# A change to a kernel

A Trainium2 kernel in raw Bass. Each change is traced through the code before it is run; then its result is given, and at the end why.

## The inputs

From the reference program:

~~~python
D_MODEL = 2048
BATCH = 1
SEQ = 256
DEPTH = 1
GLA_HEADS = 4
GLA_KEY_DIM = D_MODEL // 2
GLA_VALUE_DIM = D_MODEL
GLA_HEAD_K = GLA_KEY_DIM // GLA_HEADS
GLA_HEAD_V = GLA_VALUE_DIM // GLA_HEADS
GK_RANK = 16
GATE_LOGIT_NORMALIZER = 16.0
CHUNK = 64
CONV_WIDTH = D_MODEL
CONV_K = 3
FFN_HIDDEN = ((8 * D_MODEL + 3 * 256 - 1) // (3 * 256)) * 256
EPS = 1e-6
IN_SPLITS = [
    GLA_KEY_DIM,
    GLA_KEY_DIM,
    GLA_VALUE_DIM,
    GLA_VALUE_DIM,
    GK_RANK,
    CONV_WIDTH,
    CONV_WIDTH,
    CONV_WIDTH,
    D_MODEL,
    D_MODEL,
]
IN_COLS = int(sum(IN_SPLITS))
SPLIT_IDX = [int(i) for i in np.cumsum(IN_SPLITS)[:-1]]
HYENA_WIDTH = 1024
CONV_WIDTH_2 = 3
FILTER_EMB_DIM = 33
FILTER_HIDDEN = 64
DECAY_TARGET = 1e-2
FAST_DECAY_PCT = 0.3
SLOW_DECAY_PCT = 1.5
DECAY_SHIFT = 0.05
N_HEADS = 8
QK_NOPE_DIM = 128
QK_ROPE_DIM = 64
V_HEAD_DIM = 128
Q_LORA_RANK = 512
KV_LORA_RANK = 256
ROPE_THETA = 10000.0
Q_BLOCK = 128
ATTN_WIDTH = N_HEADS * V_HEAD_DIM
def setup_inputs(seed=0):
    out = dict(first_inputs(seed))
    for name, value in second_inputs(seed + 1).items():
        if name != "x":
            out[name + "_2"] = value
    return out
def setup_inputs(seed=0):
    import zlib
    import numpy as np
    out = dict(_drawn_inputs(seed))
    spreads = {}
    factors = {'b_gk_up': 2.764,
     'gla_norm_w': 5.776,
     'ffn_norm_w': 2.753,
     'hyena_conv_b_2': 2.846,
     'filt_b1_2': 3.19,
     'filt_b2_2': 2.746,
     'ffn_conv_b_2': 4.978}
    for name, (base, spread) in spreads.items():
        noise = np.random.default_rng([zlib.crc32(name.encode()), seed]).standard_normal(out[name].shape)
        drawn = base * np.exp(spread * noise) if base else spread * noise
        out[name] = __import__('jax').numpy.asarray(drawn.astype(out[name].dtype))
    for name, factor in factors.items():
        out[name] = (out[name] * factor).astype(out[name].dtype)
    return out
~~~

## The kernel

This version passes the check below. Parts that the changes do not touch are left out, as marked.

~~~python
from contextlib import ExitStack, contextmanager
import numpy as np
import concourse.bass as bass
from concourse import mybir
F32 = mybir.dt.float32
F32R = mybir.dt.float32r
ALU = mybir.AluOpType
ACT = mybir.ActivationFunctionType
AX = mybir.AxisListType
P = 128
D = 2048
S = 256
DT = D // P
EPS = 1e-6
FF = 5632
FT = FF // P
GROUPS = 2
GT = FT // GROUPS
KD = GT // 2
RAW = 4
SPLIT = 2
HEADS = 4
DK = 256
DV = 512
CH = 64
NCH = S // CH
RANK = 16
VEC = {}
# ... lines 29 to 38 left out
NVEC = _at
U_QKV, N_QKV = 0, 33
U_CONV, N_CONV = 33, 64
U_OUT, N_OUT = 97, 32
U_WO = 129
U_FF1 = 145
FF_UNITS = 2 * GT + 2 * DT
U_V = 17
T_V = 17
T_CONV = T_V + 2 * HEADS
T_OUT = T_CONV + N_CONV
T_WO = T_OUT + N_OUT
T_FF1 = T_WO + DT
FF_TILES = 2 * GT + DT
class Steps:
    def __init__(self, engine, sem):
        self.engine, self.sem, self.n, self.run = engine, sem, 0, 0
    def __call__(self, instruction):
        instruction.then_inc(self.sem, 1)
        self.n += 1
        return instruction
    def wait(self):
        self.engine.wait_ge(self.sem, self.n + self.run)
    @contextmanager
    def loop(self, count, per, start=0):
        with self.engine.Fori(start, start + count) as i:
            first, self.run = self.n, i * per + -start * per if start else i * per
            yield i
            assert self.n - first == per, (self.n - first, per)
        self.n, self.run = first + count * per, 0
def k_blocks(u, run=0):
    if isinstance(run, int):
        u += run
    if u >= N_UNITS:
        return None
    if U_UK <= u < U_HY2:
        return 8
    if u >= U_FF2:
        inside = (u - U_FF2) % FF2_UNITS - 2 * GT
        return DT // 2 if inside >= 0 and inside % DOWN == DOWN - 1 else DT
    inside = u - U_FF1
    return KD if 0 <= inside < GROUPS * FF_UNITS and inside % FF_UNITS >= 2 * GT else DT
ROUNDER = 1.5 * 2.0 ** 23
TURN = (6.28125, float(np.float32(2 * np.pi - 6.28125)))
PI_BELOW = 3.1415925
GATE_NORM = 16.0
POOL_WO = 1 + 2 * DT
POOL_FF1 = POOL_WO + 2 + 4 * DT
HY = 1024
HT = HY // P
LQ, LKV = 512, 256
QT, KVT = LQ // P, LKV // P
NH = 8
ROPE = 64
QK_SCALE = (P + ROPE) ** -0.5
EMB, FILT = 33, 64
U_LAT = U_FF1 + GROUPS * FF_UNITS
U_HY = U_LAT + QT + KVT + 1
N_HY = 4
U_UQ = U_HY + N_HY
U_UK = U_UQ + 3
U_UV = U_UK + 2
# ... lines 101 to 103 left out
COLS = 4
DOWN = 6
FF2_UNITS = 2 * GT + COLS * DOWN
FF2_TILES = 2 * GT + 2 * COLS
N_UNITS = U_FF2 + GROUPS * FF2_UNITS
T_LAT = T_FF1 + GROUPS * FF_TILES
T_HY = T_LAT + QT + KVT + 1
T_UQ = T_HY + N_HY
T_UK = T_UQ + 12
T_UV = T_UK + 8
# ... lines 114 to 116 left out
V_LAT = 3 * DT + FT
V_MIX = V_LAT + DT
V_FF2 = V_MIX
G_FF2 = 2 * DT + 2 + FT
def build_program(nc, d, out):
    ctx = ExitStack()
    with ctx:
        base = -(-nc.sbuf_base // 32) * 32
        def at(name, offset, shape, dt=F32):
            return nc.alloc_sbuf_tensor_at(name, shape, dt, offset=base + offset)
        KB = 1024
# ... lines 128 to 134 left out
        tmp = at("tmp", misc + 2 * KB, [P, 4, S])
# ... lines 136 to 141 left out
        A = misc + 12 * KB
# ... lines 143 to 169 left out
        spare = at("spare", A + 83 * KB + 288, [P, 1])
        hid = at("hid", A, [P, GT, 2 * S], F32R)
        xh = at("xh", A, [P, 3 * HT, S])
        q_n = at("q_n", A + 24 * KB, [P, NH, S])
        q_p = at("q_p", A + 32 * KB, [P, NH // 2, S])
        k_p = at("k_p", A + 44 * KB, [P, 1, S])
        k_n = at("k_n", A + 36 * KB, [P, NH, S])
        v2 = at("v2", A + 45 * KB, [P, 2, NH * P])
        cq_s = at("cq_s", A + 53 * KB, [P, QT, 2 * S], F32R)
        ckv_s = at("ckv_s", A + 61 * KB, [P, KVT, 2 * S], F32R)
        lat = at("lat", A + 65 * KB, [P, QT + KVT, S])
        rope = at("rope", A + 71 * KB, [P, 2, S])
        rot = at("rot", A + 73 * KB, [P, P])
        rstd1 = at("rstd1", A + 73 * KB + 512, [P, S])
        B = A + 74 * KB + 512
        qh = at("qh", B, [P, 2, S])
        kh = at("kh", B + 2 * KB, [P, 2, S])
        vh = at("vh", B + 4 * KB, [P, 2, 2 * P])
        qph = at("qph", B + 6 * KB, [P, S])
        peak = at("peak", B + 7 * KB, [P, 2, 2])
        rows = at("rows", B + 7 * KB + 32, [P, 2, 2])
        XA = 80 * KB
        prob = at("prob", A + 63 * KB, [P, 2, 2, S])
        prob_t = at("prob_t", A + 67 * KB, [P, 2, 2, S])
        lat_r = at("lat_r", B + 6 * KB, [P, 2, S])
        w_f3 = at("w_f3", A + 53 * KB, [FILT, 2 * HY])
        f_in = at("f_in", A + 61 * KB, [EMB, S])
        w_f1 = at("w_f1", A + 62 * KB, [EMB, FILT])
        w_f2 = at("w_f2", A + 62 * KB + 256, [FILT, FILT])
        f_col = at("f_col", A + 62 * KB + 512, [P, 6])
        f_arg = at("f_arg", A + 71 * KB, [FILT, S])
        f_h = at("f_h", A + 72 * KB, [FILT, S])
        window = [at("window0", B, [P, HY]), at("window1", A + 63 * KB, [P, HY])]
        dft = at("dft", B + 4 * KB, [P, 2, 2, S])
        idft = at("idft", A + 48 * KB, [P, 2, 2, S])
        f_sum = at("f_sum", A + 32 * KB, [P, 2, HY])
        f_dif = at("f_dif", A + 40 * KB, [P, 2, HY])
        u_tok = at("u_tok", A + 32 * KB, [P, 2, HY])
        part = at("part", A + 40 * KB, [P, 4, 512])
        spec = at("spec", A + 53 * KB, [P, 2, 2, HY])
        mix_sq = at("mix_sq", B, [P, QT + KVT, S])
        h_tok = at("h_tok", 64 * KB, [P, COLS, 2, 512])
        x_attn = at("x_attn", A + 32 * KB, [P, HT, 2 * S], F32R)
# ... lines 213 to 232 left out
        USED_TOP = A + 83 * KB + 292
        assert base + USED_TOP <= nc.sbuf_usable_end, (base + USED_TOP, nc.sbuf_usable_end)
        acc = ctx.enter_context(nc.psum_tensor("acc", [P, 4, 512], F32))
        aux = ctx.enter_context(nc.psum_tensor("aux", [P, 4, 512], F32))
        def sem(name):
            return ctx.enter_context(nc.semaphore(name))
# ... lines 239 to 246 left out
        small_made = sem("small_made")
        acc_free = sem("acc_free")
# ... lines 249 to 257 left out
        dve_step = sem("dve_step")
# ... lines 259 to 265 left out
        masked = sem("masked")
        o_made = sem("o_made")
        o_squared = sem("o_squared")
        o_scale = sem("o_scale")
        o_read = sem("o_read")
        act_settled = sem("act_settled")
        pe_settled = sem("pe_settled")
        gkl_made = sem("gkl_made")
        gk_made = sem("gk_made")
        out_stored = sem("out_stored")
        rstd1_made = sem("rstd1_made")
        lat_f32 = sem("lat_f32")
        lat_squared = sem("lat_squared")
        lat_summed = sem("lat_summed")
        lat_norm = sem("lat_norm")
        lat_hi = sem("lat_hi")
        lat_lo = sem("lat_lo")
        tables_loaded = sem("tables_loaded")
        quarter_made = sem("quarter_made")
        rotated = sem("rotated")
        roped = sem("roped")
        head_q = sem("head_q")
        head_rot = sem("head_rot")
        head_v = sem("head_v")
        attn_scores = sem("attn_scores")
        attn_peak = sem("attn_peak")
        attn_exp = sem("attn_exp")
        attn_prob = sem("attn_prob")
        attn_turned = sem("attn_turned")
        attn_probt = sem("attn_probt")
        attn_out = sem("attn_out")
        attn_read = sem("attn_read")
        filt_loaded = sem("filt_loaded")
        win_loaded = [sem("win_loaded0"), sem("win_loaded1")]
        dft_loaded = sem("dft_loaded")
        filt_in = sem("filt_in")
        filt_arg = sem("filt_arg")
        filt_sin = sem("filt_sin")
        filt_made = sem("filt_made")
        filt_win = sem("filt_win")
        k_spec_made = sem("k_spec_made")
        k_copied = sem("k_copied")
        u_ready = sem("u_ready")
# ... lines 309 to 316 left out
        folded = sem("folded")
        row_turned = sem("row_turned")
        h_turned = sem("h_turned")
        h_read = sem("h_read")
# ... lines 321 to 353 left out
        def column(name, tile):
            return vec[:, bass.ds(VEC[name] + tile, 1)]
        def bank(t):
            return (t + 3) % 4
        def hyena_unit(n):
            u, t = (U_HY + n, T_HY + n) if n < N_HY else (U_HY2 + n - N_HY, T_HY2 + n - N_HY)
            return u, t, n + HT if n < 2 * HT else n - 2 * HT
        LATENTS = ((0, QT), (QT, QT + KVT))
        def next_unit(u, run):
            return isinstance(run, int) and U_FF2 <= u + run < U_FF2 + 2
        def hi_part(u, run):
            return next_hi[:, u + run - U_FF2] if next_unit(u, run) else w_hi[:, u % SPLIT]
        def lo_part(u, run):
            return next_lo[:, u + run - U_FF2] if next_unit(u, run) else w_lo[:, u % SPLIT]
        def made(u, run):
            if next_unit(u, run):
                return u + run
            return U_FF2 + 2 if isinstance(run, int) and u + run == U_FF2 - 1 else run + (u + 1)
        def consumed(u, run):
            if isinstance(run, int) and U_FF2 <= u + run < U_FF2 + 4:
                return (U_WO2 + 8, U_WO2 + 8, U_FF2 - 1, U_FF2)[u + run - U_FF2]
            return run + (u - 1)
# ... lines 376 to 379 left out
            def load_x(g):
                sp.dma_start(h[:, 4 * g:4 * g + 4], d["x"][:, 4 * g:4 * g + 4]).then_inc(x_loaded[g], 16)
            def unit(u, run, src, index, width):
                if u >= RAW:
                    sp.wait_ge(lo_made, made(u - RAW, run))
                sp.dma_start(raw[:, u % RAW, 0:width], src[index][:, 0:width]).then_inc(raw_loaded[u % RAW], 16)
            def load(u0, src, n, width):
                with sp.Fori(0, n // 4) as i:
                    for j in range(4):
                        unit(u0 + j, 4 * i, src, 4 * i + j, width)
# ... lines 390 to 450 left out
        def _(act):
# ... lines 452 to 457 left out
            def settle():
                act.sem_inc(act_settled, 1)
            def split(u, run=0):
                if k_blocks(u, run) is None:
                    return
                kt = k_blocks(u, run)
                act.wait_ge(raw_loaded[u % RAW], run * 4 + 16 * (u // RAW + 1))
                if u >= SPLIT:
                    act.wait_ge(hi_used, consumed(u, run))
                    if not next_unit(u, run):
                        act.wait_ge(lo_made, made(u - SPLIT, run))
                act.activation(hi_part(u, run)[:, 0:kt * P], raw[:, u % RAW, 0:kt * P], ACT.Copy).then_inc(hi_made, 1)
            def mixed(t, run, done, n=1):
                b = bank(t)
                act.wait_ge(lo_used, done)
                act.wait_ge(acc_free, run + (t + (3 if n == 1 else 4)))
                if n == 1:
                    act.activation(small[:, b % 2], acc[:, b, S:2 * S], ACT.Copy).then_inc(small_made, 1)
                else:
                    act.activation(small[:], acc[:, b:b + 2, S:2 * S], ACT.Copy).then_inc(small_made, 2)
            def prepare(function):
                step.wait()
                step(act.activation(spare[:], column("eps", 0), function))
            def root(number):
                act.wait_ge(var_made, number)
                act.activation(scale2[:], scale2[:], ACT.Sqrt).then_inc(std_made, 1)
# ... lines 484 to 577 left out
            for g in range(GROUPS):
# ... lines 579 to 601 left out
                u1, t1 = u0 + 2 * GT, t0 + 2 * GT
                def down(run, tiles):
                    for j in range(4):
                        split(u1 + 2 * j + 2, run)
                        split(u1 + 2 * j + 3, run)
                        mixed(t1 + j, tiles, run + (u1 + 2 * j + 2))
                        if g == GROUPS - 1:
                            act.wait_ge(op_f32, tiles + (3 * DT + FT + 1 + j))
                            settle()
                            act.activation(xa[:, bass.ds(tiles + j, 1), 0:S], tmp[:, 2], ACT.Copy).then_inc(op_hi, 1)
                with act.Fori(0, DT // 4 - 1) as i:
                    down(8 * i, 4 * i)
# ... lines 614 to 618 left out
            def h_evicted(g, b):
                act.wait_ge(h_turned, g + 1)
                if g == 0:
                    act.wait_ge(h_read, 1)
                for c in range(2):
                    last = act.activation(h_tok[:, g, c], aux[:, b + c], ACT.Copy, scale=r_h[:, c:c + 1])
                last.then_inc(h_read, 1)
            for j in range(U_HY - U_LAT):
# ... lines 627 to 629 left out
                if j == 4:
                    act.wait_ge(row_turned, 1)
                    act.activation(r_h[:], aux[:, 3, 0:S:P], ACT.Copy).then_inc(h_read, 1)
                if j in (4, 6):
# ... lines 634 to 637 left out
            def stage_heads(i):
                act.activation(qh[:], q_n[:, 2 * i:2 * i + 2], ACT.Copy).then_inc(head_q, 1)
                act.activation(kh[:], k_n[:, 2 * i:2 * i + 2], ACT.Copy).then_inc(head_q, 1)
            def mixer_part(s):
# ... lines 642 to 644 left out
                if s == 2:
                    for n, (a, b) in enumerate(LATENTS):
                        act.wait_ge(lat_norm, n + 1)
                        act.activation((cq_s if n == 0 else ckv_s)[:, :, 0:S], lat[:, a:b], ACT.Copy).then_inc(lat_hi, 1)
                if s == 4:
# ... lines 650 to 706 left out
            def hyena_high(a, b):
                for k in range(a, b):
                    act.activation(x_hyena[:, k, 0:S], xh[:, 2 * HT + k], ACT.Copy, scale=column("hyena_out_gain", k)).then_inc(hyena_hi, 1)
            def attn_branch(q):
                t = T_WO2 + 2 * q
                act.wait_ge(lo_used, U_WO2 + 2 * q + 2)
                act.wait_ge(attn_rstd, 1)
                for c in range(2):
                    act.activation(branch[:, q, c], acc[:, bank(t + c)], ACT.Copy, scale=r_attn[:, c:c + 1]).then_inc(acc_free, 1)
            def mix_square(q, c):
                act.wait_ge(acc_free, T_WO2 + 2 * q + c + 5)
                if q > COLS or c:
                    act.wait_ge(mix_squared, 2 * (q - COLS) + c)
                act.activation(squares[:], branch[:, q - COLS, c], ACT.Square, scale=D ** -0.5,
                               accum_out=s_mix[:, c, q - COLS:q - COLS + 1]).then_inc(mix_squared, 1)
            def root_of(made_, number, into, mean, done):
                act.wait_ge(made_, number)
                act.activation(into, mean, ACT.Sqrt, bias=column("eps", 0)).then_inc(done, 1)
# ... lines 725 to 752 left out
            def z_high(i):
                c, g = i // COLS, i % COLS
                act.wait_ge(z_turned, i + 1)
                for k in range(4):
                    last = act.activation(xa[:, 4 * g + k, c * P:(c + 1) * P], aux[:, i % 4, k * P:(k + 1) * P], ACT.Copy,
                                          scale=column("pre_ffn_gain", 4 * g + k))
                last.then_inc(z_hi, 1)
# ... lines 760 to 777 left out
            for g in range(GROUPS):
                u0, t0 = U_FF2 + g * FF2_UNITS, T_FF2 + g * FF2_TILES
                v0, g0 = V_FF2 + g * GT, G_FF2 + g * GT
                def gated(run, pairs, ahead=1, last=False):
                    for p in range(2):
                        u, t = u0 + 2 * p, t0 + 2 * p
# ... lines 784 to 797 left out
                with act.Fori(1 - g, GT // 2 - 1) as i:
                    gated(4 * i, 2 * i)
                gated(2 * GT - 4, GT - 2, last=True)
                u1, t1 = u0 + 2 * GT, t0 + 2 * GT
                def out_square(c, k):
                    act.wait_ge(out_added, 2 * c + k + 1)
                    if c or k:
                        act.wait_ge(out_squared, 2 * c + k)
                    act.activation(squares[:], ff_out[:, c, k], ACT.Square, scale=D ** -0.5,
                                   accum_out=s_out[:, k, c:c + 1]).then_inc(out_squared, 1)
# ... lines 808 to 823 left out
        @block.gpsimd
        def _(pool):
            def fold(tiles, made, number, order):
                into = tiles[:, 4 * order[0]:4 * order[0] + 4]
                for n, g in enumerate(order[1:]):
                    pool.wait_ge(made, n + 2)
                    if n:
                        pool.wait_ge(folded, number + n)
                    pool.tensor_tensor(into, into, tiles[:, 4 * g:4 * g + 4], ALU.add).then_inc(folded, 1)
            fold(sq_all, sums_made, 0, (0, 1, 2, 3))
            pool.memset(ssum[:], 0.0).then_inc(pool_step, 1)
            with pool.Fori(0, DT) as i:
                pool.wait_ge(h_new, i + 1)
                pool.wait_ge(pool_step, 2 * i + 1)
                pool.tensor_tensor(sq[:], h[:, bass.ds(i, 1)], h[:, bass.ds(i, 1)], ALU.mult).then_inc(pool_step, 1)
                pool.wait_ge(pool_step, 2 * i + 2)
                pool.tensor_tensor(ssum[:], ssum[:], sq[:], ALU.add).then_inc(pool_step, 1)
            pool.wait_ge(sums_done, 2)
            pool.memset(ssum[:], 0.0).then_inc(pool_step, 1)
            pool.memset(ssum2[:], 0.0).then_inc(pool_step, 1)
            with pool.Fori(0, DT) as i:
                for k, (total, tile) in enumerate(((ssum, tmp[:, 3]), (ssum2, h[:, bass.ds(i, 1)]))):
                    pool.wait_ge(h_new, 2 * i + (2 * DT + 1 + k))
                    pool.wait_ge(pool_step, 4 * i + (POOL_WO + 2 + 2 * k))
                    pool.tensor_tensor(sq[:], tile, tile, ALU.mult).then_inc(pool_step, 1)
                    pool.wait_ge(pool_step, 4 * i + (POOL_WO + 3 + 2 * k))
                    pool.tensor_tensor(total[:], total[:], sq[:], ALU.add).then_inc(pool_step, 1)
        @block.vector
        def _(dve):
            step = Steps(dve, dve_step)
            def split(u, run=0):
                if k_blocks(u, run) is None:
                    return
                kt = k_blocks(u, run)
                dve.wait_ge(hi_made, made(u, run))
                if u >= SPLIT:
                    dve.wait_ge(lo_used, consumed(u, run))
                dve.tensor_tensor(lo_part(u, run)[:, 0:kt * P], raw[:, u % RAW, 0:kt * P],
                                  hi_part(u, run)[:, 0:kt * P], ALU.subtract).then_inc(lo_made, 1)
            def total(t, run, n=1):
                b = bank(t)
                if step.n:
                    step.wait()
                dve.wait_ge(small_made, run + (t + n))
                if n == 1:
                    dve.tensor_tensor(tmp[:, b % 2], acc[:, b, 0:S], small[:, b % 2], ALU.add).then_inc(acc_free, 1)
                else:
                    dve.tensor_tensor(tmp[:, 0:2], acc[:, b:b + 2, 0:S], small[:], ALU.add).then_inc(acc_free, 2)
                dve.wait_ge(acc_free, run + (t + n + 4))
            rstd2 = rstd[:].rearrange("p (a s) -> p a s", a=1).broadcast_to([P, 2, S])
            def scaled_pair():
                step(dve.tensor_tensor(tmp[:, 0:2], tmp[:, 0:2], rstd2, ALU.mult))
                step.wait()
            def norm(sums, number, source, width):
                dve.wait_ge(sums_done, sums)
                dve.tensor_scalar(scale2[:], source, 1.0 / width, EPS, ALU.mult, ALU.add).then_inc(var_made, 1)
                dve.wait_ge(std_made, number)
            dve.engine_nop().then_inc(acc_free, 4)
            dve.wait_ge(vec_loaded, 16)
            def gained(g):
                dve.wait_ge(x_loaded[g], 16)
                for m in range(4 * g, 4 * g + 4):
                    dve.tensor_scalar(xf[:, m], h[:, m], column("mix_norm_w", m), None, ALU.mult).then_inc(op_f32, 1)
# ... lines 887 to 946 left out
            def q_k(j):
                total(j, 0)
                step.wait()
                step(dve.tensor_tensor(qkv[:, j - 1], tmp[:, bank(j) % 2], rstd[:], ALU.mult))
                split(j + 2)
# ... lines 952 to 964 left out
            def head_part(hd, slot, last):
                if slot == 1:
                    dve.wait_ge(scores_made, hd + 1)
                    dve.tensor_tensor(sc[:], aux[:, 2, 0:3 * P], mask_s[:], ALU.mult).then_inc(masked, 1)
                if slot == 3 and not last:
                    stage(hd + 1)
                if slot == 4:
                    dve.wait_ge(o_squared, 2 * hd + 2)
                    dve.tensor_scalar(o_var[:], o_sum[:], 1.0 / DV, EPS, ALU.mult, ALU.add).then_inc(var_made, 1)
                if slot == 5:
                    dve.wait_ge(std_made, hd + 2)
                    dve.reciprocal(o_rstd[:], o_var[:]).then_inc(o_scale, 1)
# ... lines 977 to 1006 left out
            with step.loop(HEADS - 1, 4 * 7 + 9) as hd:
                head(hd, False)
            head(HEADS - 1, True)
            dve.wait_ge(turned_read, HEADS + 1)
            with step.loop(DT // 2, 6) as i:
# ... lines 1012 to 1037 left out
            for g in range(GROUPS):
# ... lines 1039 to 1063 left out
                u1, t1 = u0 + 2 * GT, t0 + 2 * GT
                def down(run, tiles):
                    for j in range(4):
                        t, m = t1 + j, bass.ds(tiles + j, 1)
                        split(u1 + 2 * j + 2, run)
                        total(t, tiles)
                        if g < GROUPS - 1:
                            dve.tensor_tensor(h[:, m], h[:, m], tmp[:, bank(t) % 2], ALU.add).then_inc(h_new, 1)
                        else:
                            dve.wait_ge(pool_step, 4 * tiles + (POOL_WO - 1 + 4 * j))
                            dve.tensor_tensor(tmp[:, 3], h[:, m], tmp[:, bank(t) % 2], ALU.add).then_inc(h_new, 1)
                            dve.wait_ge(h_new, 2 * tiles + (2 * DT + 1 + 2 * j))
                            dve.tensor_scalar(h[:, m], tmp[:, 3], column("final_norm_w", tiles + j), None, ALU.mult).then_inc(h_new, 1)
                            dve.wait_ge(h_new, 2 * tiles + (2 * DT + 2 + 2 * j))
                            dve.tensor_scalar(tmp[:, 2], h[:, m], column("pre_mix_gain", tiles + j), None, ALU.mult).then_inc(op_f32, 1)
                            dve.wait_ge(op_hi, tiles + (3 * DT + FT + 1 + j))
                            dve.tensor_tensor(xa[:, m, S:2 * S], tmp[:, 2], xa[:, m, 0:S], ALU.subtract).then_inc(op_lo, 1)
                        split(u1 + 2 * j + 3, run)
# ... lines 1082 to 1084 left out
            def inverse_root(number, into):
                dve.wait_ge(std_made, number)
                step(dve.reciprocal(into[:], scale2[:]))
                step.wait()
# ... lines 1089 to 1101 left out
            for j in range(U_HY - U_LAT):
                total(T_LAT + j, 0)
                dst = lat[:, j] if j < QT + KVT else k_p[:, 0]
                dve.tensor_tensor(dst, tmp[:, bank(T_LAT + j) % 2], rstd[:], ALU.mult).then_inc(lat_f32, 1)
                dve.wait_ge(lat_f32, j + 1)
                if j >= 2:
                    split(U_LAT + j + 2)
            def latent_projections():
                t = T_UQ
                for u in range(U_UQ, U_UV):
                    for c in range(4):
                        n = t - T_UQ
                        dst = q_n[:, n] if n < 8 else q_p[:, n - 8] if n < 12 else k_n[:, n - 12]
                        dve.wait_ge(small_made, t + 1)
                        dve.tensor_tensor(dst, acc[:, bank(t), 0:S], small[:, bank(t) % 2], ALU.add).then_inc(acc_free, 1)
                        t += 1
                    split(u + 2)
                for u in range(U_UV, U_HY2):
                    split(u + 2)
                dve.wait_ge(small_made, T_HY2)
                dve.engine_nop().then_inc(acc_free, T_HY2 - T_UV)
            def rotary():
                dve.wait_ge(tables_loaded, 32)
                for n, x in enumerate((q_p, k_p)):
                    tiles = NH // 2 if n == 0 else 1
                    dve.wait_ge(rotated, n + 1)
                    turned = aux[:, 0:2].rearrange("p b (a s) -> p (b a) s", s=S) if n == 0 else aux[:, 2:3, 0:S]
                    cos, sin = (rope[:, a:a + 1].broadcast_to([P, tiles, S]) for a in range(2))
                    step.wait()
                    step(dve.tensor_tensor(tmp[:, 0:tiles], turned, sin, ALU.mult))
                    step(dve.tensor_tensor(x[:], x[:], cos, ALU.mult))
                    step.wait()
                    dve.tensor_tensor(x[:], x[:], tmp[:, 0:tiles], ALU.add).then_inc(roped, 1)
                    dve.wait_ge(roped, n + 1)
            def stage_rotary(i):
                dve.tensor_copy(qph[:], q_p[:, i]).then_inc(head_rot, 1)
            def stage_values(i):
                dve.tensor_copy(vh[:], v2[:, :, 2 * P * i:2 * P * (i + 1)]).then_inc(head_v, 1)
            def read_heads(i):
                dve.wait_ge(attn_out, 2 * i + 2)
                dve.tensor_copy(q_n[:, 2 * i:2 * i + 2], aux[:, 3]).then_inc(attn_read, 2)
            def softmax(i):
                for e in range(2):
                    dve.wait_ge(attn_scores, 2 * i + (e + 1))
                    step(dve.tensor_reduce(peak[:, e], aux[:, e].rearrange("p (c s) -> p c s", c=2), AX.X, ALU.max))
                    step.wait()
                    dve.tensor_scalar(peak[:, e], peak[:, e], -QK_SCALE, None, ALU.mult).then_inc(attn_peak, 1)
                if i:
                    read_heads(i - 1)
                    stage_values(i)
                for e in range(2):
                    dve.wait_ge(attn_exp, 4 * i + (2 * e + 2))
                    step(dve.reciprocal(rows[:, e], rows[:, e]))
                    step.wait()
                    step(dve.tensor_scalar(prob[:, e, 0], prob[:, e, 0], rows[:, e, 0:1], None, ALU.mult))
# ... lines 1157 to 1173 left out
            def windowed(c):
                dve.wait_ge(filt_made, c + 1)
                dve.wait_ge(win_loaded[c], 16)
                step.wait()
                step(dve.tensor_tensor(f_sum[:, c], aux[:, 0:2], window[c][:], ALU.mult))
                step(dve.scalar_tensor_tensor(tmp[:], aux[:, 2:4], f_col[:, 4 + c:5 + c], window[c][:], ALU.mult, ALU.mult))
                step.wait()
                step(dve.tensor_tensor(f_dif[:, c], f_sum[:, c], tmp[:], ALU.subtract))
                step.wait()
                dve.tensor_tensor(f_sum[:, c], f_sum[:, c], tmp[:], ALU.add).then_inc(filt_win, 1)
                dve.wait_ge(filt_win, c + 1)
# ... lines 1185 to 1197 left out
            def convolved(c):
                dve.wait_ge(conv_made, c // 2 * 2 + 2)
                y = xh[:, 2 * HT + c]
                dve.scalar_tensor_tensor(y, y, column("hyena_bias", c), aux[:, c // 2, c % 2 * S:(c % 2 + 1) * S],
                                         ALU.mult, ALU.add).then_inc(conv_biased, 1)
            def gated_conv(a, b):
                step.wait()
                y = xh[:, 2 * HT + a:2 * HT + b]
                dve.tensor_tensor(y, y, xh[:, a:b], ALU.mult).then_inc(conv_done, 1)
            def mixer_part(s):
# ... lines 1208 to 1213 left out
                if s == 1:
                    step.wait()
                    for n, (a, b) in enumerate(LATENTS):
                        for k in range(a, b):
                            gain = column("kv_norm_gain" if n else "q_norm_gain", k - a)
                            last = dve.scalar_tensor_tensor(lat[:, k], lat[:, k], gain, lat_r[:, n], ALU.mult, ALU.mult)
                            if k < b - 1:
                                step(last)
                        last.then_inc(lat_norm, 1)
                if s == 2:
                    for n, (a, b) in enumerate(LATENTS):
                        dst = ckv_s if n else cq_s
                        dve.wait_ge(lat_hi, n + 1)
                        step.wait()
                        dve.tensor_tensor(dst[:, :, S:2 * S], lat[:, a:b], dst[:, :, 0:S], ALU.subtract).then_inc(lat_lo, 1)
                if s == 4:
                    rotary()
# ... lines 1231 to 1281 left out
            def folded_squares(sq_tiles, made_, done):
                dve.wait_ge(made_, 1)
                for n in (4, 2):
                    step(dve.tensor_tensor(sq_tiles[:, 0:n], sq_tiles[:, 0:n], sq_tiles[:, n:2 * n], ALU.add))
                    step.wait()
                dve.tensor_tensor(sq_tiles[:, 0], sq_tiles[:, 0], sq_tiles[:, 1], ALU.add).then_inc(done, 1)
            def hyena_low(a, b):
                for k in range(a, b):
                    dve.wait_ge(hyena_hi, k + 1)
                    dve.scalar_tensor_tensor(x_hyena[:, k, S:2 * S], xh[:, 2 * HT + k], column("hyena_out_gain", k), x_hyena[:, k, 0:S],
                                             ALU.mult, ALU.subtract).then_inc(hyena_lo, 1)
# ... lines 1293 to 1307 left out
            def hyena_branch(q, c):
                t, b = T_WO2 + 2 * q + c, branch[:, q - COLS, c]
                if q == 2 * COLS - 1 and c == 0:
                    dve.wait_ge(half_done, 1)
                else:
                    dve.wait_ge(lo_used, U_WO2 + 2 * q + 2)
                if q == COLS and c == 0:
                    step.wait()
                    dve.wait_ge(acc_free, T_WO2 + 2 * COLS + 4)
                dve.scalar_tensor_tensor(b, acc[:, bank(t)], r_hyena[:, c:c + 1], b, ALU.mult, ALU.add).then_inc(acc_free, 1)
            def branch_gain(q, c):
                g = q - COLS
                dve.wait_ge(row_loaded, 16)
                dve.wait_ge(mix_squared, 2 * g + c + 1)
                step(dve.tensor_tensor(branch[:, g, c], branch[:, g, c], post_row[:, g * 512:(g + 1) * 512], ALU.mult))
            def mix_sum(c):
                dve.wait_ge(mix_squared, 2 * COLS - 1 + c)
                dve.tensor_reduce(r_mix[:, c:c + 1], s_mix[:, c], AX.X, ALU.add).then_inc(mix_mean, 1)
            def mix_rstd(c):
                dve.wait_ge(mix_root, c + 1)
                step(dve.reciprocal(r_mix[:, c:c + 1], r_mix[:, c:c + 1]))
            def residual(i):
                c, g = i // COLS, i % COLS
                step.wait()
                dve.scalar_tensor_tensor(h_tok[:, g, c], branch[:, g, c], r_mix[:, c:c + 1], h_tok[:, g, c], ALU.mult, ALU.add)\
                   .then_inc(z_made, 1)
            def z_low(i):
                c, g = i // COLS, i % COLS
                dve.wait_ge(z_hi, i + 1)
                for k in range(4):
                    dve.scalar_tensor_tensor(xa[:, 4 * g + k, S + c * P:S + (c + 1) * P], aux[:, i % 4, k * P:(k + 1) * P],
                                             column("pre_ffn_gain", 4 * g + k), xa[:, 4 * g + k, c * P:(c + 1) * P],
                                             ALU.mult, ALU.subtract).then_inc(z_lo, 1)
# ... lines 1341 to 1426 left out
                def out_sum(c, k):
                    if c == COLS - 1 and k == 0:
                        dve.wait_ge(last_half, 1)
                    else:
                        dve.wait_ge(lo_used, u1 + DOWN * (c + 1))
                    dve.tensor_tensor(ff_out[:, c, k], ff_out[:, c, k], acc[:, bank(t1 + 2 * c + k)], ALU.add).then_inc(out_added, 1)
                def out_gain(c, k):
                    if c == 0 and k == 0:
                        dve.wait_ge(row_loaded, 32)
                    dve.wait_ge(out_squared, 2 * c + k + 1)
                    step(dve.tensor_tensor(ff_out[:, c, k], ff_out[:, c, k], last_row[:, c * 512:(c + 1) * 512], ALU.mult))
                def out_rstd(k):
                    dve.wait_ge(out_squared, 2 * COLS - 1 + k)
                    dve.tensor_reduce(r_out[:, k:k + 1], s_out[:, k], AX.X, ALU.add).then_inc(out_mean, 1)
                    dve.wait_ge(out_root, k + 1)
                    step(dve.reciprocal(r_out[:, k:k + 1], r_out[:, k:k + 1]))
                def finished(c, k):
                    step.wait()
                    dve.scalar_tensor_tensor(h_tok[:, c, k], ff_out[:, c, k], r_out[:, k:k + 1], h_tok[:, c, k], ALU.mult, ALU.add)\
                       .then_inc(fin_made, 1)
# ... lines 1447 to 1468 left out
        def _(pe):
            def high(u, run, bnk, x, kt, k0=0, first=True, ready=None):
                pe.wait_ge(hi_made, made(u, run))
                for k in range(kt):
                    if ready and k in ready:
                        pe.wait_ge(op_lo, ready[k])
                    last = pe.matmul(acc[:, bnk], w_hi[:, u % SPLIT, k * P:(k + 1) * P], x[:, k0 + k],
                                     start=first and k == 0, stop=False)
                last.then_inc(hi_used, 1)
            def low(u, run, bnk, x, kt, k0=0, final=True):
                pe.wait_ge(lo_made, run + (u + 1))
                for k in range(kt):
                    last = pe.matmul(acc[:, bnk, S:2 * S], w_lo[:, u % SPLIT, k * P:(k + 1) * P], x[:, k0 + k, 0:S],
                                     start=False, stop=final and k == kt - 1)
                last.then_inc(lo_used, 1)
            def unit(u, run, t, trun, x, ready=None):
                pe.wait_ge(acc_free, trun + (t + 1))
                high(u, run, bank(t), x, DT, ready=ready)
                low(u, run, bank(t), x, DT)
            def first_two(u, t, x, v0, groups):
                for start, end in groups:
                    pe.wait_ge(op_lo, v0 + end)
                    for j in range(2):
# ... lines 1492 to 1504 left out
                        if end == DT:
                            last.then_inc(lo_used, 1)
            def by_tokens(u, t, x, k0, n, first, final, tokens=(0, 1), release=True, ready=None):
                pe.wait_ge(hi_made, made(u, 0))
                for k in range(n):
# ... lines 1510 to 1526 left out
            SINGLES = ((0, 12), (12, 14), (14, 15), (15, 16))
            def settle():
                pe.sem_inc(pe_settled, 1)
            def late(v0):
                return {0: v0 + 12, 12: v0 + 13, 13: v0 + 14, 14: v0 + 15, 15: v0 + 16}
            def column_sums(dst, tiles):
                for k, tile in enumerate(tiles):
                    last = pe.matmul(dst, ones[:], tile, start=(k == 0), stop=(k == len(tiles) - 1))
                return last
# ... lines 1536 to 1552 left out
            def values(run, trun, g):
                t = T_V + 2 * g
                pe.wait_ge(acc_free, trun + (t + 2))
                for m in range(4):
# ... lines 1557 to 1566 left out
                    for k in range(4):
                        for c in range(2):
                            last = pe.matmul(acc[:, bank(t + c)], xa[:, 4 * m + k, c * P:(c + 1) * P],
                                             w_lo[:, u % SPLIT, k * DV:(k + 1) * DV], start=False, stop=(m == 3 and k == 3))
                    last.then_inc(lo_used, 1)
            pe.wait_ge(gate_in, 1)
# ... lines 1573 to 1578 left out
            def head_part(hd, slot):
# ... lines 1580 to 1594 left out
                if slot == 2:
                    pe.wait_ge(masked, hd + 1)
                    settle()
                    v = [v_tok[:, bass.ds(hd, 1), c] for c in range(2)]
                    pe.matmul(aux[:, 0], sc[:, 0:P], v[0], start=True, stop=True)
                    pe.matmul(aux[:, 1], sc[:, P:2 * P], v[0], start=True, stop=False)
                    pe.matmul(aux[:, 1], sc[:, 2 * P:3 * P], v[1], start=False, stop=True).then_inc(o_made, 1)
                if slot == 7:
                    pe.wait_ge(o_read, 2 * hd + 2)
# ... lines 1604 to 1623 left out
            for g in range(GROUPS):
                u0, t0 = U_FF1 + g * FF_UNITS, T_FF1 + g * FF_TILES
                if g == 0:
                    for j in range(4):
                        unit(u0 + j, 0, t0 + j, 0, xa, ready=late(2 * DT) if j == 0 else None)
                        if j == 0:
                            pe.wait_ge(pool_step, POOL_WO)
                            pe.matmul(aux[:, 0, 0:S], ones[:], ssum[:], start=True, stop=True).then_inc(sums_done, 1)
                first = 1 if g == 0 else 0
                with pe.Fori(first, GT // 2) as i:
# ... lines 1634 to 1644 left out
            def turn_h(g, b):
                for c in range(2):
                    for k in range(4):
                        last = pe.transpose(aux[:, b + c, k * P:(k + 1) * P], h[:, 4 * g + k, c * P:(c + 1) * P], ident[:])
                last.then_inc(h_turned, 1)
            for j in range(U_HY - U_LAT):
# ... lines 1651 to 1655 left out
                if j == 3:
                    pe.wait_ge(rstd1_made, 1)
                    pe.wait_ge(var_made, HEADS + 4)
                    for c in range(2):
                        last = pe.transpose(aux[:, 3, c * P:(c + 1) * P], rstd1[:, c * P:(c + 1) * P], ident[:])
                    last.then_inc(row_turned, 1)
                    turn_h(0, 0)
                if j == 5:
                    pe.wait_ge(h_read, 1)
                    turn_h(1, 2)
            def latent_projections():
                t = T_UQ
                for u in range(U_UQ, U_UV):
# ... lines 1669 to 1671 left out
                    for c in range(4):
                        pe.wait_ge(acc_free, t + c + 1)
                        for k in range(kt):
                            w = slice(k * 512 + c * P, k * 512 + (c + 1) * P)
                            last = pe.matmul(acc[:, bank(t + c)], w_hi[:, u % SPLIT, w], x[:, k], start=(k == 0), stop=False)
                    last.then_inc(hi_used, 1)
                    pe.wait_ge(lo_made, u + 1)
                    for c in range(4):
                        for k in range(kt):
                            w = slice(k * 512 + c * P, k * 512 + (c + 1) * P)
                            last = pe.matmul(acc[:, bank(t + c), S:2 * S], w_lo[:, u % SPLIT, w], x[:, k, 0:S],
                                             start=False, stop=(k == kt - 1))
                        last.then_inc(lo_used if c == 3 else quarter_made, 1)
                    t += 4
                for u in range(U_UV, U_HY2):
                    pe.wait_ge(acc_free, t + 2)
                    pe.wait_ge(hi_made, u + 1)
                    for c in range(2):
                        for k in range(KVT):
                            for half in range(2):
                                x = ckv_s[:, k, half * S + c * P:half * S + (c + 1) * P]
                                last = pe.matmul(acc[:, bank(t + c)], x, w_hi[:, u % SPLIT, k * 512:(k + 1) * 512],
                                                 start=(k == 0 and half == 0), stop=False)
                    last.then_inc(hi_used, 1)
                    pe.wait_ge(lo_made, u + 1)
                    for c in range(2):
                        for k in range(KVT):
                            last = pe.matmul(acc[:, bank(t + c)], ckv_s[:, k, c * P:(c + 1) * P],
                                             w_lo[:, u % SPLIT, k * 512:(k + 1) * 512], start=False, stop=(k == KVT - 1))
                    last.then_inc(lo_used, 1)
                    t += 2
            def rotation():
                pe.wait_ge(tables_loaded, 32)
                pe.wait_ge(acc_free, T_UK + 4)
                pe.wait_ge(lat_f32, QT + KVT + 1)
                for k in range(NH // 2):
                    last = pe.matmul(aux[:, k // 2, k % 2 * S:(k % 2 + 1) * S], rot[:], q_p[:, k], start=True, stop=True)
                last.then_inc(rotated, 1)
                pe.matmul(aux[:, 2, 0:S], rot[:], k_p[:, 0], start=True, stop=True).then_inc(rotated, 1)
            def scores(i):
                pe.wait_ge(roped, 2)
                pe.wait_ge(head_q, 2 * i + 2)
                pe.wait_ge(head_rot, i + 1)
                if i >= 2:
                    pe.wait_ge(filt_arg, i - 1)
                for e in range(2):
                    for c in range(2):
                        dst = aux[:, e, c * S:(c + 1) * S]
                        q, r = slice(c * P, (c + 1) * P), slice(e * ROPE, (e + 1) * ROPE)
                        pe.matmul(dst, qh[:, e, q], kh[:, e], start=True, stop=False)
                        last = pe.matmul(dst, qph[r, q], k_p[r, 0], start=False, stop=True)
                    last.then_inc(attn_scores, 1)
            def turn_probabilities(i):
                for e in range(2):
                    pe.wait_ge(attn_prob, 2 * i + (e + 1))
                    for c in range(2):
                        for k in range(2):
                            last = pe.transpose(aux[:, 2 - 2 * e, k * S + c * P:k * S + (c + 1) * P],
                                                prob[:, e, c, k * P:(k + 1) * P], ident[:])
                    last.then_inc(attn_turned, 1)
            def weighted_values(i):
                pe.wait_ge(head_v, i + 1)
                if i:
                    pe.wait_ge(attn_read, 2 * i)
                for e in range(2):
                    pe.wait_ge(attn_probt, 2 * i + (e + 1))
                    for k in range(2):
                        last = pe.matmul(aux[:, 3, e * S:(e + 1) * S], vh[:, k, e * P:(e + 1) * P], prob_t[:, e, k],
                                         start=(k == 0), stop=(k == 1))
                    last.then_inc(attn_out, 1)
            def spectrum(n, inputs, made):
                f, cols = slice(n // 2 * P, (n // 2 + 1) * P), slice(n % 2 * 512, n % 2 * 512 + 512)
                for table, x in enumerate(inputs):
                    for c in range(2):
                        last = pe.matmul(aux[:, n % 2 * 2 + table], dft[:, table, c, f], x[:, c, cols], start=(c == 0), stop=(c == 1))
                last.then_inc(made, 1)
            def mixer_part(s):
# ... lines 1749 to 1765 left out
                if s == 8:
                    pe.wait_ge(filt_loaded, 5 * 16)
                    pe.matmul(aux[0:FILT, 1, 0:S], w_f1[:], f_in[:], start=True, stop=True).then_inc(filt_in, 1)
                if s == 10:
                    pe.wait_ge(filt_sin, 1)
                    pe.matmul(aux[0:FILT, 1, 0:S], w_f2[:], f_h[:], start=True, stop=True).then_inc(filt_in, 1)
                if s in (14, 15):
                    c = s - 14
# ... lines 1774 to 1778 left out
                    for n in range(4):
                        last = pe.matmul(aux[:, n], f_h[:, c * P:(c + 1) * P], w_f3[:, n * 512:(n + 1) * 512], start=True, stop=True)
                    last.then_inc(filt_made, 1)
                if s in (16, 17):
# ... lines 1783 to 1812 left out
            for n in range(3 * HT):
# ... lines 1814 to 1816 left out
                if n == N_HY - 1:
                    latent_projections()
            def token_sums(dst, tile, ready, done):
                pe.wait_ge(ready, 1)
                for c in range(2):
                    last = pe.matmul(dst[:, c:c + 1], tile[:, c * P:(c + 1) * P], ones[:, 0:1], start=True, stop=True)
                last.then_inc(done, 1)
            for q in range(2 * COLS):
# ... lines 1825 to 1829 left out
                if q < 2 * COLS - 1:
                    by_tokens(u, t, x, 0, 4, True, False, ready=ready[0])
                    by_tokens(u + 1, t, x, 4, 4, False, True, ready=ready[1])
                if q == 0:
                    pe.wait_ge(conv_biased, HT)
# ... lines 1835 to 1837 left out
            def turn_z(i):
                c, g = i // COLS, i % COLS
                pe.wait_ge(z_made, i + 1)
                if i >= 4:
                    pe.wait_ge(z_lo, 4 * (i - 4) + 4)
                for k in range(4):
                    last = pe.transpose(aux[:, i % 4, k * P:(k + 1) * P], h_tok[:, g, c, k * P:(k + 1) * P], ident[:])
                last.then_inc(z_turned, 1)
            u, t = U_WO2 + 14, T_WO2 + 14
            by_tokens(u, t, x_hyena, 0, 4, True, False, tokens=(0,), release=False)
            by_tokens(u + 1, t, x_hyena, 4, 4, False, True, tokens=(0,), release=False).then_inc(half_done, 1)
            by_tokens(u, t, x_hyena, 0, 4, True, False, tokens=(1,))
            turn_z(0)
            by_tokens(u + 1, t, x_hyena, 4, 4, False, True, tokens=(1,))
            def first_part(i):
                c, g = i // COLS, i % COLS
                pe.wait_ge(z_lo, 4 * i + 4)
                for j in range(2):
                    u = U_FF2 + j
                    dst = acc[:, bank(T_FF2 + j)].rearrange("p (a s) -> p a s", a=2)
                    if i == 0:
                        pe.wait_ge(acc_free, T_FF2 + j + 1)
                        pe.wait_ge(hi_made, made(u, 0))
                    for k in range(4 * g, 4 * g + 4):
                        x = xa[:, k].rearrange("p (a s) -> p a s", a=2)[:, :, c * P:(c + 1) * P]
                        last = pe.matmul(dst[:, :, c * P:(c + 1) * P], hi_part(u, 0)[:, k * P:(k + 1) * P], x, start=(k == 0), stop=False)
                    if i == 2 * COLS - 1:
                        last.then_inc(hi_used, 1)
                    if i == 0:
                        pe.wait_ge(lo_made, made(u, 0))
                    for k in range(4 * g, 4 * g + 4):
                        last = pe.matmul(dst[:, 1, c * P:(c + 1) * P], lo_part(u, 0)[:, k * P:(k + 1) * P], xa[:, k, c * P:(c + 1) * P],
                                         start=False, stop=(k == DT - 1))
                    if i == 2 * COLS - 1:
# ... lines 1872 to 1906 left out
def _layout(i):
    f = np.ascontiguousarray
    def blocks(w, cols=P):
        k, c = w.shape
        w = w.reshape(k // P, P, c // cols, cols).transpose(2, 1, 0, 3)
        return f(w).reshape(c // cols, P, k // P * cols)
    def columns(*vs):
        return [v.reshape(-1, P).T for v in vs]
    def halves(w):
        w = w.reshape(GROUPS, 2, KD, P, DT, P).transpose(0, 4, 1, 3, 2, 5)
        return f(w).reshape(GROUPS, 2 * DT, P, KD * P)
    def paired(w):
        w = blocks(w)
        return f(np.stack([w[:FT], w[FT:]], 1)).reshape(GROUPS, 2 * GT, P, D)
# ... lines 1921 to 1938 left out
    ang = np.tile(ang, (1, 4)).T
# ... lines 1940 to 1990 left out
def kernel(**inputs):
# ... lines 1992 to 1995 left out
    for name, a in _layout({n: np.asarray(v) for n, v in inputs.items()}).items():
        a = np.ascontiguousarray(a)
        arrays[f"in_{name}"] = a
        aps[name] = nc.dram_tensor(f"in_{name}", a.shape, mybir.dt.from_np(a.dtype), kind="ExternalInput").ap()
    out = nc.dram_tensor("out", (2, P, D), F32, kind="ExternalOutput").ap()
# ... lines 2001 to 2004 left out
~~~

## The check

Each version is built for the chip and then run in the instruction-level simulator with its race detector on. The run must end, and the outputs must be finite and agree with the reference within bounds. A version can fail by a data race, a semaphore race, a deadlock, NaN or inf, wrong values, a read of memory that it has not written, or a refusal by the build. The simulator fills memory that was never written with NaN and refuses most reads of bytes that still belong to an earlier tile.

## Change 1, to the kernel above

~~~diff
--- before.py
+++ after.py
@@ -188,6 +188,7 @@
         qph = at("qph", B + 6 * KB, [P, S])
         peak = at("peak", B + 7 * KB, [P, 2, 2])
         rows = at("rows", B + 7 * KB + 32, [P, 2, 2])
+        k_pad = [at("k_pad0", A + 73 * KB + 512, [P, S]), at("k_pad1", B + 7 * KB + 256, [P, S])]
         XA = 80 * KB
         prob = at("prob", A + 63 * KB, [P, 2, 2, S])
         prob_t = at("prob_t", A + 67 * KB, [P, 2, 2, S])
@@ -284,6 +285,7 @@
         quarter_made = sem("quarter_made")
         rotated = sem("rotated")
         roped = sem("roped")
+        pad_cleared = sem("pad_cleared")
         head_q = sem("head_q")
         head_rot = sem("head_rot")
         head_v = sem("head_v")
@@ -848,6 +850,10 @@
                     pool.tensor_tensor(sq[:], tile, tile, ALU.mult).then_inc(pool_step, 1)
                     pool.wait_ge(pool_step, 4 * i + (POOL_WO + 3 + 2 * k))
                     pool.tensor_tensor(total[:], total[:], sq[:], ALU.add).then_inc(pool_step, 1)
+            pool.wait_ge(row_turned, 1)
+            pool.wait_ge(lat_norm, 2)
+            pool.memset(k_pad[0][ROPE:P], 0.0).then_inc(pad_cleared, 1)
+            pool.memset(k_pad[1][0:ROPE], 0.0).then_inc(pad_cleared, 1)
         @block.vector
         def _(dve):
             step = Steps(dve, dve_step)
@@ -1131,8 +1137,12 @@
                     step(dve.tensor_tensor(tmp[:, 0:tiles], turned, sin, ALU.mult))
                     step(dve.tensor_tensor(x[:], x[:], cos, ALU.mult))
                     step.wait()
-                    dve.tensor_tensor(x[:], x[:], tmp[:, 0:tiles], ALU.add).then_inc(roped, 1)
-                    dve.wait_ge(roped, n + 1)
+                    if n == 0:
+                        dve.tensor_tensor(x[:], x[:], tmp[:, 0:tiles], ALU.add).then_inc(roped, 1)
+                        dve.wait_ge(roped, 1)
+                    for e in range(2 if n else 0):
+                        r = slice(e * ROPE, (e + 1) * ROPE)
+                        dve.tensor_tensor(k_pad[e][r], x[r, 0], tmp[r, 0], ALU.add).then_inc(roped, 1)
             def stage_rotary(i):
                 dve.tensor_copy(qph[:], q_p[:, i]).then_inc(head_rot, 1)
             def stage_values(i):
@@ -1709,7 +1719,8 @@
                 last.then_inc(rotated, 1)
                 pe.matmul(aux[:, 2, 0:S], rot[:], k_p[:, 0], start=True, stop=True).then_inc(rotated, 1)
             def scores(i):
-                pe.wait_ge(roped, 2)
+                pe.wait_ge(roped, 3)
+                pe.wait_ge(pad_cleared, 2)
                 pe.wait_ge(head_q, 2 * i + 2)
                 pe.wait_ge(head_rot, i + 1)
                 if i >= 2:
@@ -1717,9 +1728,9 @@
                 for e in range(2):
                     for c in range(2):
                         dst = aux[:, e, c * S:(c + 1) * S]
-                        q, r = slice(c * P, (c + 1) * P), slice(e * ROPE, (e + 1) * ROPE)
+                        q = slice(c * P, (c + 1) * P)
                         pe.matmul(dst, qh[:, e, q], kh[:, e], start=True, stop=False)
-                        last = pe.matmul(dst, qph[r, q], k_p[r, 0], start=False, stop=True)
+                        last = pe.matmul(dst, qph[:, q], k_pad[e][:], start=False, stop=True)
                     last.then_inc(attn_scores, 1)
             def turn_probabilities(i):
                 for e in range(2):
~~~

### Trace

1. The diff, hunk by hunk.
 - New `k_pad`: two [P, S] F32 tensors, at A+73 KB+512 and B+7 KB+256.
 - New semaphore `pad_cleared`.
 - Pool tail: waits on `row_turned` 1 and `lat_norm` 2, then two half-partition memsets.
 - `rotary`: for n=0 the add and wait stay; for n=1 two half adds go into `k_pad[e]`, and the wait `roped` n+1 goes away.
 - `scores` waits: `roped` 3 and `pad_cleared` 2.
 - `scores` matmul: full-height `qph[:, q]` against `k_pad[e][:]`.

2. Bytes of `k_pad[0]`. [P, 256] F32 is 1024 bytes a partition, so it covers A+73.5 KB to A+74.5 KB. That is exactly `rstd1`, and B starts where it ends. `rot` ends at A+73.5 KB, `f_h` at 73 KB, `lat` at 71 KB, `spec` at 69 KB. Does anything still need `rstd1`? The printed reader is PE at j == 3: `pe.transpose(aux[:, 3, ...], rstd1[...])`, whose last one increments `row_turned`. Pool waits for `row_turned` 1. DVE writes rows 0:64 only in `rotary` after `rotated` 2, a PE increment issued well after the transposes; the Trainium skill's TensorE page says matmuls start and complete in program order. Both overwrites therefore follow the read.

3. Bytes of `k_pad[1]`. With B = A+74.5 KB it covers A+81.75 KB to A+82.75 KB. `peak` (16 bytes at B+7 KB) and `rows` (16 bytes at +32) end at B+7 KB+48, below +256. `qph` ends at B+7 KB. `spare` at A+83 KB+288 is above, and `USED_TOP` is unchanged.
 Overlaps among the printed tensors: `lat_r` (B+6 to B+8 KB) and `dft` (B+4 to B+8 KB). `mix_sq` ends at B+6 KB, `window0` at B+4 KB. These bytes, and the last 256 bytes, from B+8 KB, may also hold tensors from omitted lines; those lines are not printed.

4. Is `lat_r` dead when Pool clears? The printed reads are `dve.scalar_tensor_tensor(lat[:, k], lat[:, k], gain, lat_r[:, n], ...)`: k=0..3 for n=0, k=4,5 for n=1. `last.then_inc(lat_norm, 1)` runs for k=3 and k=5, so the count ends at 2. Pool waits for 2, and the DVE queue is strict FIFO, so k=4 is behind it as well. DVE's own later write follows `lat_hi` 2, which ACT raises only after `lat_norm` 2. No read of `lat_r` remains open.

5. Could the `dft` load land on `k_pad[1]` while PE still reads it? The load's waits are in omitted lines. The old tenants bound them, though. `rows` lies in `dft`'s last kilobyte (table 1, c=1), the same one `k_pad[1]` overlaps. The last use of `rows` is in softmax(3), after `attn_scores` has reached 8, which PE increments after its last `k_pad` read. A load that is safe for `rows` is safe here.

6. Semaphore counts. `roped`: 1 from n=0, then e=0 makes 2 and e=1 makes 3. PE waits for 3. The remaining `dve.wait_ge(roped, 1)` is met by the n=0 add. `pad_cleared`: exactly two increments, both Pool, and PE waits for 2. Any omitted wait for `roped` 2 would now be met after the e=0 add, later than every read of `rope` and of `aux[:, 2]`, which are earlier steps.

7. Can the new Pool waits hang? Pool reaches them after its second loop over DT, which ends with the second FF1 down projection. `row_turned` comes from PE at j=3 of the latents, `lat_norm` from DVE at s == 1. Printed code gives neither a dependence on `pad_cleared`; only `scores` waits for it, afterwards. No cycle.

8. Every byte PE reads in the new matmul must be written. `k_pad[0]`: rows 64:128 memset, rows 0:64 DVE. `k_pad[1]`: rows 0:64 memset, rows 64:128 DVE. Together 128 rows × 256 columns each. Pool and DVE touch disjoint partitions, so their lack of mutual order is harmless. `qph` is written whole by `tensor_copy(qph[:], q_p[:, i])`, and PE waits for `head_rot` i+1.

9. Arithmetic. For e=0 the old contraction was over rows 0:64 of `qph` and `k_p`; the new one adds rows 64:128 times zero. For e=1 the halves swap. `qph` is finite, so the padding adds zero. `k_p` itself no longer receives its final sum; its printed reader after rotation was the replaced matmul. The start/stop pair on `dst` is unchanged.

10. Operand legality. `x[r, 0]`, `tmp[r, 0]` and `k_pad[e][r]` are all [64, 256] with equal start partitions, 0 or 64, so the two-SBUF-input quadrant hazard does not arise. Pool touches SBUF only. The F32 matmul has 128 rows on both sides, starting at partition 0.

11. The removed DVE wait. Before the half adds, `step.wait()` covers both the write of `tmp[:, 0:1]` and `x *= cos`, so their inputs have landed. Afterwards nothing in `rotary` waits for the adds. Who writes `tmp[:, 0]` next? If `mixer_part(4)` follows unit 4, unit 5's `total` is the candidate. Constants: T_CONV=25, T_OUT=89, T_WO=121, T_FF1=137, T_LAT=257, T_HY=264, T_UQ=268, T_UK=280, T_UV=288, T_HY2=293. Unit 5 is tile 293, bank (293+3)%4 = 0, slot 0: the same slot (units counted from 1; in `hyena_unit` n is 4).
 `total`'s `step.wait()` covers steps only, not these adds. The hazard is a later DVE write after an earlier DVE read. One FIFO engine streams them in order, so the value is safe. The code often waits even for that pattern (in `windowed`, `step.wait()` before `f_sum` is overwritten), so a strict detector could object. What lies between is partly left out (`mixer_part`, the unit loop).

12. Later users once attention starts: DVE's `softmax(0)` waits for `attn_scores`, which PE raises after `roped` 3. From there on the adds are proven complete, so `windowed`'s use of `tmp` is ordered.

13. Weighing. Counts, coverage, lifetimes and arithmetic all close. The riskiest new access is the clearing of `k_pad[1]` over `lat_r`, closed by `pool.wait_ge(lat_norm, 2)`. What remains is the unwaited same-engine reuse of `tmp[:, 0]`, plus the unseen tenants of the bytes of `k_pad[1]`. The forecast is a pass, with a data race as the main alternative.

Verdict before the run: it passes the check (chance of passing: 70 in 100).

### Result

The version failed with a data race.

~~~text
RaceCondition: Single-core race (core 0)
WRITE(tmp_55) without proper synchronization with prior op READ(tmp_55) which is DVE instruction #1147, but this WRITE is only synchronized with DVE instructions through #1146.
Prior Instruction I-5850 : DVE TensorTensor wait:S[dve_step]>=261 out=[dt.float32@k_pad0_108_set:[[256, 64], [1, 256]]] in=[dt.float32@k_p_93_set:[[256, 64], [1, 256]], dt.float32@tmp_55_set:[[1024, 64], [1, 256]]] op=AluOpType.add  update:S[roped]++1
Current Instruction I-5859 : DVE TensorTensor wait:S[small_made]>=294 out=[dt.float32@tmp_55_set:[[1024, 128], [1, 256]]] in=[dt.float32@acc_set:[[2048, 128], [1, 256]], dt.float32@small_54_set:[[512, 128], [1, 256]]] op=AluOpType.add  update:S[acc_free]++1
~~~

## Why change 1 failed

Another version passed the same check. Against the failing version:

~~~diff
--- before.py
+++ after.py
@@ -1143,6 +1143,7 @@
                     for e in range(2 if n else 0):
                         r = slice(e * ROPE, (e + 1) * ROPE)
                         dve.tensor_tensor(k_pad[e][r], x[r, 0], tmp[r, 0], ALU.add).then_inc(roped, 1)
+                dve.wait_ge(roped, 3)
             def stage_rotary(i):
                 dve.tensor_copy(qph[:], q_p[:, i]).then_inc(head_rot, 1)
             def stage_values(i):
~~~

`rotary` ends with two half adds that read `tmp`: `dve.tensor_tensor(k_pad[e][r], x[r, 0], tmp[r, 0], ALU.add).then_inc(roped, 1)`. The change left `dve.wait_ge(roped, 1)` only under `if n == 0`, so no printed DVE line in `rotary` waits for these adds. The next writer of `tmp[:, 0]` is `total(t, run)`. Tile 293 gives bank (293+3)%4 = 0, slot 0, and its wait is `small_made` 293+1 = 294, the value in the message. Its `step.wait()` counts `dve_step` only, while the adds increment `roped`. DVE is therefore known complete through #1146, and #1147, the e=0 add, is still a pending read.

The message decides the rule: the checker wants a wait or an explicit drain even between a read and a later write on the Vector engine. The passing kernel had it: `dve.wait_ge(roped, n + 1)` also ran for n=1.

The repair's `dve.wait_ge(roped, 3)` follows all three increments and truly orders both adds before the write.

On a chip this looks harmless. The Trainium skill's VectorE page calls an instruction held when its start quadrant changes. The e=1 add starts at partition 64, in another quadrant than the e=0 add, and so waits for it to finish; a later instruction back at partition 0 is held in turn. That is a model, and it was not run.

The trace in hindsight. Step 11 stopped short. It found the exact pair, with the units counted from 1: "Unit 5 is tile 293, bank (293+3)%4 = 0, slot 0", and "`total`'s `step.wait()` covers steps only, not these adds". It then wrote that "the value is safe", which does not settle what the detector accepts, and that "a strict detector could object", but it left that question open.

The printed code pointed to the answer. The removed `dve.wait_ge(roped, n + 1)` stood directly after the last read of `tmp`, and `windowed` has `step.wait()` before it overwrites `f_sum`. The step cited the second of these; step 13 still discounted it.

Step 12 is right only for DVE work after `softmax(0)`; the `total` of tile 293 came with the adds still unproven, so that step could not close step 11. Step 13 wrongly named the clearing of `k_pad[1]` the riskiest new access, and ranked the fault as an alternative instead of the forecast. The other counts hold: T_LAT=257, T_HY2=293, `roped` 3, `pad_cleared` 2.

To carry over. When a change splits or re-signals a same-engine operation and drops the wait behind it, find the next writer of each buffer it read and check that a wait or an explicit drain covers that operation. For this checker, queue order on the Vector engine does not order a read before a later write.
